# Schedule of the weight-sum spill steps across the attention head loop

A Trainium2 kernel in Tile, reviewed for correctness before it was run.

## The reference

~~~python
import math
import jax, jax.numpy as jnp
from jax import lax
import numpy as np
D_MODEL = 1024
BATCH = 1
SEQ = 512
DEPTH = 1
CHUNK = 64
LEFT_CHUNKS = 8
BAND = LEFT_CHUNKS + 1
N_HEADS = 16
HEAD_DIM = 64
D_ATTN = N_HEADS * HEAD_DIM
MAX_REL = 128
D_RNN = D_MODEL
N_RG_BLOCKS = 16
RG_BLOCK = D_RNN // N_RG_BLOCKS
CONV_W = 4
RG_C = 8.0
D_FF = ((8 * D_MODEL // 3 + 255) // 256) * 256
IN_COLS = 3 * D_ATTN + 2 * D_RNN + 2 * D_MODEL
EPS = 1e-6
NEG_INF = -1e30
kernel_name = "hybrid_chunked_attn_rglru_gated_block"
def rmsnorm(x, g):
    xf = x.astype(jnp.float32)
    var = jnp.mean(xf * xf, axis=-1, keepdims=True)
    return (xf * lax.rsqrt(var + EPS) * g.astype(jnp.float32)).astype(x.dtype)
def rel_bias_band(table):
    i = jnp.arange(CHUNK)[:, None]
    m = jnp.arange(BAND * CHUNK)[None, :]
    dist = i - m + LEFT_CHUNKS * CHUNK
    idx = jnp.clip(dist, -MAX_REL, MAX_REL) + MAX_REL
    return table[:, idx]
def chunked_band_attention(q, k, v, rel_table):
    B, S, _ = q.shape
    nc = S // CHUNK
    q = q.reshape(B, nc, CHUNK, N_HEADS, HEAD_DIM)
    k = k.reshape(B, nc, CHUNK, N_HEADS, HEAD_DIM)
    v = v.reshape(B, nc, CHUNK, N_HEADS, HEAD_DIM)
    pad = jnp.zeros((B, LEFT_CHUNKS, CHUNK, N_HEADS, HEAD_DIM), k.dtype)
    kp = jnp.concatenate([pad, k], axis=1)
    vp = jnp.concatenate([pad, v], axis=1)
    kb = jnp.concatenate([kp[:, j:j + nc] for j in range(BAND)], axis=2)
    vb = jnp.concatenate([vp[:, j:j + nc] for j in range(BAND)], axis=2)
    scale = 1.0 / math.sqrt(HEAD_DIM)
    s = jnp.einsum('bnqhd,bnkhd->bhnqk', q, kb).astype(jnp.float32) * scale
    s = s + rel_bias_band(rel_table).astype(jnp.float32)[None, :, None, :, :]
    key_chunk = jnp.arange(nc)[:, None] - LEFT_CHUNKS + (jnp.arange(BAND * CHUNK)[None, :] // CHUNK)
    valid = key_chunk >= 0
    s = jnp.where(valid[None, None, :, None, :], s, NEG_INF)
    p = jax.nn.softmax(s, axis=-1).astype(v.dtype)
    o = jnp.einsum('bhnqk,bnkhd->bnqhd', p, vb)
    return o.reshape(B, S, D_ATTN)
def causal_depthwise_conv(x, w, b):
    S = x.shape[1]
    xp = jnp.pad(x, ((0, 0), (CONV_W - 1, 0), (0, 0)))
    y = sum(xp[:, j:j + S] * w[j] for j in range(CONV_W))
    return y + b
def rg_lru(x, w_r, b_r, w_i, b_i, lam):
    B, S, D = x.shape
    xb = x.reshape(B, S, N_RG_BLOCKS, RG_BLOCK)
    r = jax.nn.sigmoid(jnp.einsum('bsnd,nde->bsne', xb, w_r).reshape(B, S, D) + b_r)
    i = jax.nn.sigmoid(jnp.einsum('bsnd,nde->bsne', xb, w_i).reshape(B, S, D) + b_i)
    log_a = -RG_C * r.astype(jnp.float32) * jax.nn.softplus(-lam.astype(jnp.float32))
    a = jnp.exp(log_a)
    mult = jnp.sqrt(-jnp.expm1(2.0 * log_a))
    bx = mult * (i * x).astype(jnp.float32)
    def combine(left, right):
        a1, b1 = left
        a2, b2 = right
        return a1 * a2, a2 * b1 + b2
    _, h = lax.associative_scan(combine, (a, bx), axis=1)
    return h.astype(x.dtype)
def setup_inputs(seed: int = 0) -> dict:
    key = jax.random.key(seed)
    ks = jax.random.split(key, 20)
    L = DEPTH
    def nrm(k, shape, fan_in):
        return jax.random.normal(k, shape, jnp.float32) * (fan_in ** -0.5)
    x = jax.random.normal(ks[0], (BATCH, SEQ, D_MODEL), jnp.float32)
    norm_mix_g = 1.0 + 0.05 * jax.random.normal(ks[1], (L, D_MODEL), jnp.float32)
    w_in = nrm(ks[2], (L, D_MODEL, IN_COLS), D_MODEL)
    b_merge = 0.01 * jax.random.normal(ks[3], (L, 2 * D_MODEL), jnp.float32)
    rel_table = 0.5 * jax.random.normal(ks[4], (L, N_HEADS, 2 * MAX_REL + 1), jnp.float32)
    w_attn_out = nrm(ks[5], (L, D_ATTN, D_MODEL), D_ATTN)
    conv_w = nrm(ks[6], (L, CONV_W, D_RNN), CONV_W)
    conv_b = 0.01 * jax.random.normal(ks[7], (L, D_RNN), jnp.float32)
    w_rg_r = nrm(ks[8], (L, N_RG_BLOCKS, RG_BLOCK, RG_BLOCK), RG_BLOCK)
    b_rg_r = 0.01 * jax.random.normal(ks[9], (L, D_RNN), jnp.float32)
    w_rg_i = nrm(ks[10], (L, N_RG_BLOCKS, RG_BLOCK, RG_BLOCK), RG_BLOCK)
    b_rg_i = 0.01 * jax.random.normal(ks[11], (L, D_RNN), jnp.float32)
    u = jax.random.uniform(ks[12], (L, D_RNN), jnp.float32, 0.9, 0.999)
    a0 = u ** (1.0 / RG_C)
    rg_lambda = jnp.log(a0) - jnp.log1p(-a0)
    w_rnn_out = nrm(ks[13], (L, D_RNN, D_MODEL), D_RNN)
    w_o = nrm(ks[14], (L, D_MODEL, D_MODEL), D_MODEL)
    norm_ffn_g = 1.0 + 0.05 * jax.random.normal(ks[15], (L, D_MODEL), jnp.float32)
    w_ffn_in = nrm(ks[16], (L, D_MODEL, 2 * D_FF), D_MODEL)
    w_ffn_out = nrm(ks[17], (L, D_FF, D_MODEL), D_FF)
    final_norm_g = 1.0 + 0.05 * jax.random.normal(ks[18], (D_MODEL,), jnp.float32)
    return {"x": x, "norm_mix_g": norm_mix_g, "w_in": w_in, "b_merge": b_merge,
            "rel_table": rel_table, "w_attn_out": w_attn_out, "conv_w": conv_w,
            "conv_b": conv_b, "w_rg_r": w_rg_r, "b_rg_r": b_rg_r, "w_rg_i": w_rg_i,
            "b_rg_i": b_rg_i, "rg_lambda": rg_lambda, "w_rnn_out": w_rnn_out, "w_o": w_o,
            "norm_ffn_g": norm_ffn_g, "w_ffn_in": w_ffn_in, "w_ffn_out": w_ffn_out,
            "final_norm_g": final_norm_g}
def reference(x, norm_mix_g, w_in, b_merge, rel_table, w_attn_out, conv_w, conv_b,
              w_rg_r, b_rg_r, w_rg_i, b_rg_i, rg_lambda, w_rnn_out, w_o,
              norm_ffn_g, w_ffn_in, w_ffn_out, final_norm_g):
    h = x
    splits = [D_ATTN, 2 * D_ATTN, 3 * D_ATTN, 3 * D_ATTN + D_RNN,
              3 * D_ATTN + 2 * D_RNN, 3 * D_ATTN + 2 * D_RNN + D_MODEL]
    for l in range(DEPTH):
        xn = rmsnorm(h, norm_mix_g[l])
        u = jnp.einsum('bsd,de->bse', xn, w_in[l])
        q, k, v, xr, gr, ga, gb = jnp.split(u, splits, axis=-1)
        ya = chunked_band_attention(q, k, v, rel_table[l]) @ w_attn_out[l]
        xc = causal_depthwise_conv(xr, conv_w[l], conv_b[l])
        hr = rg_lru(xc, w_rg_r[l], b_rg_r[l], w_rg_i[l], b_rg_i[l], rg_lambda[l])
        yb = (hr * jax.nn.gelu(gr)) @ w_rnn_out[l]
        gates = jax.nn.sigmoid(jnp.concatenate([ga, gb], axis=-1) + b_merge[l])
        g_a, g_b = jnp.split(gates, 2, axis=-1)
        h = h + (g_a * ya + g_b * yb) @ w_o[l]
        hn = rmsnorm(h, norm_ffn_g[l])
        gu = hn @ w_ffn_in[l]
        g, up = jnp.split(gu, 2, axis=-1)
        h = h + (jax.nn.silu(g) * up) @ w_ffn_out[l]
    return rmsnorm(h, final_norm_g)
_drawn_inputs = setup_inputs
def setup_inputs(seed=0):
    import zlib
    import numpy as np
    out = dict(_drawn_inputs(seed))
    spreads = {}
    factors = {'norm_mix_g': 2.9,
     'b_merge': 25.827,
     'conv_b': 3.199,
     'b_rg_r': 38.212,
     'b_rg_i': 34.542,
     'norm_ffn_g': 4.39}
    for name, (base, spread) in spreads.items():
        noise = np.random.default_rng([zlib.crc32(name.encode()), seed]).standard_normal(out[name].shape)
        drawn = base * np.exp(spread * noise) if base else spread * noise
        out[name] = __import__('jax').numpy.asarray(drawn.astype(out[name].dtype))
    for name, factor in factors.items():
        out[name] = (out[name] * factor).astype(out[name].dtype)
    return out
~~~

## The kernel before

This version deadlocked:

~~~text
DeadlockException: Deadlock detected!
Tile h0_4565 (needed by I-4569, InstDMACopy from kernel.py::839) is waiting for a slot of tag 'z' of pool 'z' (bufs=4); all of that tag's slots are held by zb0_438, zb2_439, zb4_440, zb6_441.
Tile spill_fg2_3737 (needed by I-3738, InstDMACopy from kernel.py::495) is waiting for a slot of tag 'big2' of pool 'rnn' (bufs=1); all of that tag's slots are held by aT4_3598.
Tile po_ya4_4420 (needed by I-4431, InstMatmult from kernel.py::62) is waiting for a slot of tag 'mm' of pool 'ps' (bufs=4); all of that tag's slots are held by po_ya0_4246, po_ya1_4295, po_ya2_4334, po_ya3_4385.
Tile whl_ya6_0_4423 (needed by I-4424, InstActivation from kernel.py::66) is waiting for a slot of tag 'whl' of pool 'wp' (bufs=4); all of that tag's slots are held by whl_ya0_4_4144, whl_ya2_4_4254, whl_ya4_0_4337, whl_ya4_4_4342.
Tile raw_t2_1_4578 (needed by I-4579, InstDMACopy from kernel.py::790) is waiting for a slot of tag 'raw' of pool 'wp' (bufs=3); all of that tag's slots are held by raw_t2_0_4573, raw_ya6_0_4421, raw_ya6_4_4426.
If the tiles on a line above must be live at the same time, raise bufs= for their tag or give some of them another tag.
  line 1324, in kernel: with tile.TileContext(nc, schedule_with_timeline_sim=True) as tc:
~~~

Parts that the change does not touch are left out, as marked.

~~~python
from contextlib import ExitStack
import concourse.bass as bass
import concourse.tile as tile
from concourse import mybir
from concourse._compat import with_exitstack
from concourse.masks import make_identity
F32 = mybir.dt.float32
F32R = mybir.dt.float32r
AF = mybir.ActivationFunctionType
ALU = mybir.AluOpType
PSUM = bass.MemoryType.PSUM
P = 128
D = 1024
S = 512
KT = D // P
NT = S // P
HEADS = 16
HD = 64
DFF = 2816
FT = DFF // P
MAXREL = 128
EPS = 1e-6
NEG = -1e30
GELU_C = 0.7978845608028654
GELU_A = 0.044715
C_Q, C_K, C_V, C_XR, C_GR, C_GA, C_GB = (i * D for i in range(7))
V_CW, V_CB, V_BR, V_BI, V_LAM, V_BM, V_GF = 0, 32, 40, 48, 56, 64, 80
NV = 88
CW = 256
@with_exitstack
def block_kernel(ctx: ExitStack, tc: tile.TileContext, x, norm_mix_g, w_in, b_merge, rel_table,
# ... lines 32 to 35 left out
    def pool_of(name, bufs=1, side="left"):
        return tc.tile_pool(name=name, bufs=bufs, side=side, reuse_waits="tile")
# ... lines 38 to 41 left out
    top.tile([P, 120], F32, name="top_fill")
    cp = ctx.enter_context(pool_of("cp"))
    cp.tile([P, 40], F32, name="cp_fill")
# ... lines 45 to 52 left out
    ps = ctx.enter_context(tc.tile_pool(name="ps", bufs=2, space=PSUM, reuse_waits="tile"))
    rg_stack = ExitStack()
    rgp = rg_stack.enter_context(tc.tile_pool(name="rg", bufs=1, space=PSUM, reuse_waits="tile"))
    dr = ctx.enter_context(tc.tile_pool(name="dr", bufs=1, space=bass.MemoryType.DRAM))
    def f(ap):
        return ap.bitcast(F32)
    def mm_tile(name, tag="mm"):
        return ps.tile([P, S], F32, tag=tag, bufs=4 if tag == "mm" else 2, name=name)
# ... lines 61 to 104 left out
    def load(name, k):
# ... lines 106 to 113 left out
        raw = pl.tile([P, n, wide], F32, tag="raw", bufs=bufs, name=f"raw_{name}_{k}")
# ... lines 115 to 125 left out
    def weight_sums(name):
# ... lines 127 to 133 left out
        s21, s34 = (sums_room.tile([P, 2, 4, P], F32, tag=tag, bufs=1, name=f"{tag}_{name}")
# ... lines 135 to 142 left out
        for group in ((("a11", a11), ("a12", a12)), (("s2", s2), ("s1", s1)), (("s3", s3), ("s4", s4)), (("a22", a22),)):
# ... lines 144 to 147 left out
            o = pl.tile([P, len(group), 2, 4, P], F32R, tag=tag, bufs=bufs, name=f"whl_{name}_{group[0][0]}")
# ... lines 149 to 156 left out
    def prefetch(n):
        while len(made) < min(n, len(chunks), index.get(barrier[0], len(chunks))):
# ... lines 159 to 165 left out
            for k in range(0, kts, step):
# ... lines 167 to 170 left out
                if (name, k) in homes:
                    pl, tag, bufs, each = homes[name, k]
                    for i in range(0, n_, each):
                        hl = pl.tile([P, 2, each, wide], F32R, tag=tag, bufs=bufs, name=f"whl_{name}_{k + i}")
# ... lines 175 to 177 left out
                hl = wp.tile([P, 2, n_, wide], F32R, tag="whl", bufs=4, name=f"whl_{name}_{k}")
# ... lines 179 to 202 left out
    def block_product(name, i, right, c):
        w = weights(name)
        p = ps.tile([P, 256], F32, tag="mm", bufs=4, name=f"p_{name}")
        q = (ss, ps)[i % 2].tile([P, 2, 256], F32, tag="st"[i % 2], bufs=2, name=f"q_{name}")
        a, b = (tg_.tile([P, 2, 256], F32, tag="tg", name=f"keep{n}_{name}") for n in "ab")
# ... lines 208 to 223 left out
    xt = [nm.tile([P, D], F32, name=f"x{t}") for t in range(NT)]
    for t in range(2):
        sp.dma_start(out=xt[t][:], in_=x[t * P:(t + 1) * P, :])
    idle = tg_.tile([P, S], mybir.dt.bfloat16, tag="tg", name="idle")
    dve.memset(idle[:], 0.0)
    busy = ps.tile([P, S], F32, tag="mm", bufs=4, name="busy")
    for _ in range(16):
        pe.matmul(busy[:], idle[:, 0:P], idle[:], start=True, stop=True)
    gm_r = nm.tile([8, P], F32, name="gm_r")
    act.dma_start(out=gm_r[:], in_=norm_mix_g.rearrange("(t p) -> t p", p=P))
    ident = cp.tile([P, P], F32, name="ident")
    make_identity(nc, ident[:])
    eps_t = cp.tile([P, 1], F32, name="eps_t")
    dve.memset(eps_t[:], EPS)
    warm = cp.tile([P, 1], F32, name="warm")
# ... lines 239 to 244 left out
    wrg_raw = nm.tile([P, 8, P], F32, name="wrg_raw")
# ... lines 246 to 250 left out
    vr = nm.tile([NV, P], F32, name="vr")
# ... lines 252 to 255 left out
    tab = nm.tile([HEADS, 2 * MAXREL + 1], F32, name="tab")
    act.dma_start(out=tab[:], in_=rel_table)
    def rstd(ssq, name):
        sd = cp.tile([P, 1], F32, tag="sd", bufs=4, name=f"sd_{name}")
        act.activation(sd[:], ssq, AF.Sqrt, bias=eps_t[:], scale=1.0 / D)
        rs = cp.tile([P, 1], F32, tag="rs", bufs=4, name=f"rs_{name}")
        dve.reciprocal(rs[:], sd[:])
        return rs
    def scaled(pl, src, ssq, name, t):
        rs = rstd(ssq[t], f"{name}{t}")
        xsc = pl.tile([P, D], F32, tag="xs", bufs=2, name=f"xs_{name}{t}")
        dve.tensor_scalar(xsc[:], src[t][:], rs[:, 0:1], None, ALU.mult)
        return xsc, rs
    def turned(xs, jp, g, dst, half, name, whole_of=None):
        pt = ps.tile([P, 2, 256], F32, tag="t", bufs=2, name=f"pt_{name}{half}_{jp}")
# ... lines 271 to 287 left out
    def features(pl, tag, name):
        t = pl.tile([P, KT, 2, S], F32R, tag=tag, name=name)
        return t, [t[:, k] for k in range(KT)]
    ssq = []
    def squares(t):
        junk = nm.tile([P, D], F32, tag="junk", bufs=1, name=f"junk{t}")
        q = cp.tile([P, 1], F32, tag="ssq", bufs=4, name=f"ssq{t}")
        act.activation(junk[:], xt[t][:], AF.Square, accum_out=q[:])
        ssq.append(q[:])
    gm_p = ps.tile([P, S], F32, tag="t", bufs=2, name="gm_p")
    pe.transpose(gm_p[:, 0:8], gm_r[:], ident[0:8, 0:8])
    gm = cp.tile([P, 8], F32, name="gm")
# ... lines 300 to 317 left out
    vp = ps.tile([P, S], F32, tag="t", bufs=2, name="vp")
    pe.transpose(vp[:, 0:NV], vr[:], ident[0:NV, 0:NV])
    vc = cp.tile([P, NV], F32, name="vc")
    dve.tensor_copy(vc[:], vp[:, 0:NV])
    hb = cp.tile([P, 40], F32, name="hb")
# ... lines 323 to 327 left out
    ext = nm.tile([HEADS, 640], F32, tag="junk", bufs=1, name="ext")
    ext_d = dr.tile([HEADS, 640], F32, name="ext_d")
# ... lines 330 to 332 left out
    def bias_tile(h):
        b = aw.tile([P, S], F32, tag="bias", bufs=2, name=f"bias{h}")
# ... lines 335 to 340 left out
    def softplus_neg():
        lam = vc[:, V_LAM:V_LAM + 8]
        al = cp.tile([P, 8], F32, name="sp_al")
        act.activation(al[:], lam, AF.Abs)
        e = cp.tile([P, 8], F32, name="sp_e")
        act.activation(e[:], al[:], AF.Exp, scale=-1.0)
        e2 = cp.tile([P, 8], F32, name="sp_e2")
        dve.tensor_scalar(e2[:], e[:], 2.0, None, ALU.add)
        r = cp.tile([P, 8], F32, name="sp_r")
        dve.reciprocal(r[:], e2[:])
        s = cp.tile([P, 8], F32, name="sp_s")
        dve.tensor_mul(s[:], e[:], r[:])
        s2 = cp.tile([P, 8], F32, name="sp_s2")
        pool.tensor_mul(s2[:], s[:], s[:])
        poly = cp.tile([P, 8], F32, name="sp_p")
# ... lines 356 to 362 left out
        neg = cp.tile([P, 8], F32, name="sp_n")
        dve.tensor_scalar(neg[:], lam, -1.0, 0.0, ALU.mult, ALU.max)
        dve.scalar_tensor_tensor(neg[:], poly[:], 2.0, neg[:], ALU.mult, ALU.add)
        sp2 = cp.tile([P, 8], F32, name="sp2")
        dve.tensor_scalar(sp2[:], neg[:], 2.0, None, ALU.mult)
        sp4 = cp.tile([P, 8], F32, name="spm4")
# ... lines 369 to 371 left out
    wrg = rw2.tile([P, 2, 8, P], F32R, bufs=1, name="wrg")
# ... lines 373 to 380 left out
    def rnn_conv(j, po_xr):
        def tap(w):
            return vc[:, V_CW + 8 * w + j:V_CW + 8 * w + j + 1]
        xc = rw.tile([P, S], F32, tag="xc", name=f"xc{j}")
# ... lines 385 to 387 left out
        xch = rw2.tile([P, 2, S], F32R, tag="xch", name=f"xch{j}")
# ... lines 389 to 391 left out
    def rnn_gelu(j, po_gr):
        g = rw.tile([P, S], F32, tag="g", name=f"g{j}")
# ... lines 394 to 398 left out
    def rnn_gates(j, xc, xch, g):
        pos = rgp.tile([P, 2, S], F32, tag="rg", bufs=1, name=f"rg{j}")
# ... lines 401 to 405 left out
        tr, ti = (rw.tile([P, S], F32, tag=f"gt{n}", bufs=(2, 3)[n], name=f"gt{j}_{n}") for n in range(2))
# ... lines 407 to 410 left out
        if j % 2 == 0:
            u_pairs.append(rw.tile([P, 2, S], F32, tag="u", bufs=2, name=f"u{j}"))
# ... lines 413 to 416 left out
        a = rw.tile([P, S], F32, tag="a", bufs=3, name=f"a{j}")
# ... lines 418 to 421 left out
    def big(n, shape, dtype, name):
        return rnp.tile(shape, dtype, tag=f"big{n}", bufs=1, name=name)
# ... lines 424 to 451 left out
    zs = [zp.tile([P, 2, S], F32, tag="z", name=f"zb{j}") for j in range(0, KT, 2)]
# ... lines 453 to 456 left out
    def drams(name):
        return [dr.tile([P, 2, S], F32, name=f"{name}_{n}") for n in range(4)]
# ... lines 459 to 484 left out
    def spill_of(w, u, pl, tag, bufs):
        name, unit, to = {id(w_v): ("v", units_v, sums_v), id(w_o): ("o", units_o, sums_o)}.get(id(w), ("f", units, sums_d))
        r = [pl.tile([P, 2, S], F32, tag=tag, bufs=bufs, name=f"spill{name}{u}_{n}")[:] for n in range(4)]
        return spill(w, unit[u], to[u], r, w is w_o)
    first_sums = {name: [dr.tile([P, 2, 4, P], F32, name=f"sums_{name}_{n}") for n in range(2)] for name in ahead_names}
# ... lines 490 to 522 left out
    ss = ctx.enter_context(tc.tile_pool(name="ss", bufs=2, space=PSUM, reuse_waits="tile"))
# ... lines 524 to 530 left out
    def q_tile(pr):
        po = mm_tile(f"po_q{pr}")
        project(po, weights(f"qk{pr}"), 0, xnT)
        q = qk_pool(pr).tile([P, 2, S], F32R, tag="qk", bufs=3, name=f"q{pr}")
# ... lines 535 to 540 left out
    def k_tile(pr):
        po = mm_tile(f"po_k{pr}")
        project(po, weights(f"qk{pr}"), 1, xnT)
        kh = qk_pool(pr).tile([P, 2, S], F32R, tag="qk", bufs=3, name=f"kh{pr}")
        kl = qk_pool(pr).tile([P, 2, S], F32R, tag="qk", bufs=3, name=f"kl{pr}")
# ... lines 546 to 562 left out
    def scores(h):
# ... lines 564 to 568 left out
        if h + 1 < HEADS:
            biases.append(bias_tile(h + 1))
        bias = biases[h]
        lsum = cp.tile([P, NT], F32, tag="lsum", bufs=2, name=f"l{h}")
        nmax = cp.tile([P, NT], F32, tag="nmax", bufs=2, name=f"m{h}")
        rl = cp.tile([P, NT], F32, tag="rl", bufs=2, name=f"rl{h}")
        prob = [aw2.tile([P, (qb + 1) * P], F32, tag=f"p{qb}", name=f"p{h}_{qb}") for qb in range(NT)]
        banks = [ss.tile([P, S], F32, tag="s", bufs=2, name=f"s{h}_{i}") for i in range(2)] + [mm_tile(f"s{h}_2")]
        scs = [banks[0][:, 0:P], banks[0][:, P:3 * P], banks[1][:, 0:3 * P], banks[2][:]]
        for qb in range(NT):
            w = (qb + 1) * P
            qs = q[:, e, qb * P:(qb + 1) * P]
            pe.matmul(scs[qb], qs, kh[:, e, 0:w], start=True, stop=False)
            pe.matmul(scs[qb], qs, kl[:, e, 0:w], start=False, stop=True)
        with tc.high_priority(offset=400):
            for qb in range(NT):
                w = (qb + 1) * P
                dve.tensor_tensor_reduce(prob[qb][:], scs[qb], bias[:, S - w:S], -1.0, 3e38, ALU.add, ALU.min, nmax[:, qb:qb + 1])
                exp = act.activation(prob[qb][:], prob[qb][:], AF.Exp, bias=nmax[:, qb:qb + 1], scale=-1.0, accum_out=lsum[:, qb:qb + 1])
                if qb:
                    at = slice(qb if qb > 1 else 0, qb + 1)
                    inverse = dve.reciprocal(rl[:, at], lsum[:, at])
            for qb in range(NT):
                pool.tensor_scalar(prob[qb][:], prob[qb][:], rl[:, qb:qb + 1], 1.0, ALU.mult, ALU.mult)
        anchors[:] = [exp, inverse]
        if h + 1 < HEADS:
            tc.keep_in_program_order(masked(biases[h + 1]))
        return prob
    def transposed(h, prob):
        pp = [aw2.tile([P, 2, S], F32R, tag="pt", bufs=4, name=f"pp{h}_{i}") for i in range(3)]
        pt = [mm_tile(f"pT{h}_{i}", ("t", "t", "mm")[i]) for i in range(3)]
        for qb in range(NT):
            for kb in range(qb + 1):
                at = qb - min(kb, 2) if kb < 3 else 2
                pe.transpose(pt[min(kb, 2)][:, at * P:(at + 1) * P], prob[qb][:, kb * P:(kb + 1) * P], ident[:])
        for i, n in enumerate((512, 384, 384)):
            split(pp[i][:, 0, 0:n], pp[i][:, 1, 0:n], pt[i][:, 0:n])
        return pp
    aT = []
    aT_pairs = []
    oacc = []
    def weigh(h, pp):
        pr, e = divmod(h, 2)
        own, other = halves(e)
        if e == 0:
            oacc.append(tg_.tile([P, S], F32, tag="tg", name=f"oacc{pr}"))
        acc = oacc[pr]
        po = mm_tile(f"o{h}")
        for kb in range(NT):
            i, lo, n = ((0, 0, 512), (1, 0, 384), (2, 0, 256), (2, 256, 128))[kb]
            st = vs[pr // 4][kb][:, pr % 4, 2 * e:2 * e + 2].rearrange("p a d -> p (a d)")
            for part in range(2):
                pe.matmul(po[:, S - n:S], st, pp[i][:, part, lo:lo + n], start=kb == 0 and part == 0, stop=kb == NT - 1 and part == 1)
        act.activation(acc[own, :], po[other, :], AF.Copy)
        dve.tensor_add(acc[own, :], po[own, :], acc[own, :])
        if e == 1:
            outputs.append(pr)
    outputs = []
    def output():
        if not outputs:
            return
        pr = outputs.pop()
        if pr % 2 == 0:
            aT_pairs.append(big(pr // 2, [P, 2, 2, S], F32R, f"aT{pr}"))
        o = aT_pairs[-1][:, pr % 2]
        split(blocks(o[:, 0]), blocks(o[:, 1]), backwards(oacc[pr][:]))
        aT.append(o)
    za_tiles = []
    def gate_a(j):
        if j % 2 == 0:
            za = aw.tile([P, 2, S], F32, tag="v", bufs=8, name=f"za{j}")
            za_tiles.append(za)
            ta.extend(za[:, c] for c in range(2))
        gate(0, j)
    laid = ("q1 k1 | q2", "k2 |", "q3 |", "k3 |", "q4 |", "k4 |", "q5 |", "k5 |",
            "q6 | g0", "k6 |", "g1 | q7", "k7 |", "g2 | g3", "g4 |", "g5 | g6", "g7 |")
    kinds = {"q": q_tile, "k": k_tile, "g": gate_a}
    def project_all(names):
        for n in names.split():
            kinds[n[0]](int(n[1:]))
    lo_half, hi_half = slice(0, 256), slice(256, S)
    sources = {"b11": (0, 0), "b21": (1, 0), "b22": (1, 1), "t1": 0, "t2": 1, "t3": 2, "t4": 3}
    wv, xv32, xv = {}, {}, {}
    def wv_part(name, u):
        n = sources[name]
        raw = wp.tile([P, 2, S], F32, tag="raw", bufs=3, name=f"raw_v{name}_{u}")
        sp.dma_start(out=raw[:], in_=sums_v[u][n][:] if name[0] == "t" else square(w_v, units_v[u][n[0]], n[1]))
        hl = wp.tile([P, 2, 2, S], F32R, tag="whl", bufs=4, name=f"whl_v{name}_{u}")
        split_pair(hl, raw[:])
        wv[name, u] = hl
    def blocks_v(name):
        for u in range(2):
            wv_part(name, u)
    def xn_block(which, part):
        i, j = int(which[0]) - 1, int(which[1]) - 1
        return f(xnT_all[:, 4 * j:4 * j + 4, part, (lo_half, hi_half)[i]])
    def xv_sum(name):
        o = xv32[name] = aw.tile([P, 4, 256], F32, tag="v", bufs=8, name=f"xv32_{name}")
        o = o[:]
        add, sub = "tensor_add", "tensor_sub"
        if name in ("s1", "s3"):
            (first_, a_), (then, b_) = (("add", "21"), ("add", "22")) if name == "s1" else (("add", "11"), ("sub", "21"))
            getattr(dve, add if then == "add" else sub)(o, xn_block(a_, 1), xn_block(b_, 1))
            dve.tensor_add(o, o, xn_block(a_, 0))
            getattr(dve, add if then == "add" else sub)(o, o, xn_block(b_, 0))
        elif name == "s2":
            dve.tensor_sub(o, xv32["s1"][:], xn_block("11", 0))
            dve.tensor_sub(o, o, xn_block("11", 1))
        else:
            dve.tensor_sub(o, xn_block("12", 0), xv32["s2"][:])
            dve.tensor_add(o, o, xn_block("12", 1))
    def xv_split(n, name):
        o = xv[name] = big(n, [P, 2, 4, 256], F32R, f"xv_{name}")
        split(o[:, 0], o[:, 1], xv32[name][:])
    def xv_at(name, u, k, part, tok):
        if name[0] == "s":
            return xv[name][:, part, 2 * u + k, tok]
        i, j = int(name[1]) - 1, int(name[2]) - 1
        return xnT[4 * j + 2 * u + k][:, part, i * 256 + tok.start:i * 256 + tok.stop]
    def v_multiply(a, b, banks, start, tokens=range(2)):
        for i in tokens:
            tok = slice(i * P, (i + 1) * P)
            for u in range(2):
                w = wv[b, u]
                for k in range(2):
                    mm3(banks[i][:], xv_at(a, u, k, 0, tok), xv_at(a, u, k, 1, tok), w[:, 0, k], w[:, 1, k],
                        start and u == 0 and k == 0, u == 1 and k == 1, parts=True)
    def by_heads(ap):
        return ap.rearrange("p (a b d) -> p a b d", a=4, b=2)
    def v_of(gr, t):
        v = aw.tile([P, 4, 4, HD], F32R, tag="v", bufs=8, name=f"v{gr}_{t}")
        vs.setdefault(gr, {})[t] = v
        return v
    kept = {}
    def v_keep(gr, t, bank):
        at = gr, t // 2
        if at not in kept:
            kept[at] = aw.tile([P, 2, S], F32, tag="qk", bufs=3, name=f"kept{gr}_{t}")
        act.activation(kept[at][:, t % 2], bank[:], AF.Copy)
    def v_split(gr, t, src):
        v = v_of(gr, t)
        split(v[:, :, 0::3], v[:, :, 1:3], by_heads(src))
    def v_finish(gr, t, bank):
        whole = kept[gr, t // 2][:, t % 2]
        dve.tensor_add(whole, bank[:], whole)
        v_split(gr, t, whole)
    for j in range(KT):
        if j in (1, 3):
            at_once(spill_of(w_o, j // 2, aw, "v", 8))
        if j in (4, 5, 6, 7):
            xv_sum(("s1", "s2", "s4", "s3")[j - 4])
        if j == 6:
            blocks_v("b11")
        if j == 7:
            blocks_v("b21")
        po = mm_tile(f"po_yb{j}")
        project(po, weights(f"yb{j - j % 2}", 1 if j < 6 else 0), j % 2, rnn)
        dve.scalar_tensor_tensor(zB[j], zB[j], 1.0, po[:], ALU.add, ALU.mult)
    with tc.manual_schedule(engines={mybir.EngineType.PE}):
        chain, second = ([mm_tile(f"pv_{tag}{i}", tag) for i in range(2)] for tag in ("mm", "t"))
        fifth = [ss.tile([P, S], F32, tag="s", bufs=2, name=f"pv_s{i}") for i in range(2)]
        for n, name in enumerate(("s1", "s2", "s4", "s3")):
            if n < 2:
                xv_split(n, name)
        v_multiply("a11", "b11", chain, True)
        for i in range(2):
            v_keep(0, i, chain[i])
        blocks_v("t1")
        v_multiply("a12", "b21", second, True)
        for i in range(2):
            v_finish(0, i, second[i])
        blocks_v("t2")
        xv_split(2, "s4")
        v_multiply("s1", "t1", fifth, True)
        for i in range(2):
            v_keep(1, 2 + i, fifth[i])
        blocks_v("b22")
        xv_split(3, "s3")
        v_multiply("s2", "t2", chain, False)
        for i in range(2):
            v_keep(1, i, chain[i])
        blocks_v("t3")
        v_multiply("s4", "b22", fifth, False)
        for i in range(2):
            v_finish(1, i, fifth[i])
        blocks_v("t4")
        v_multiply("s3", "t3", chain, False, (0,))
        v_finish(1, 2, chain[0])
        prob = scores(0)
        v_multiply("s3", "t3", chain, False, (1,))
        v_finish(1, 3, chain[1])
        weights("qk1", 0)
        for i in range(2):
            v_multiply("a22", "t4", chain, False, (i,))
            v_split(0, 2 + i, chain[i][:])
    def spills():
        r = [big(n, [P, 2, 2, S], F32, f"spill_a{n}") for n in (2, 3)]
        yield from spill(w_ffn_out, units[0], sums_d[0], [r[n // 2][:, n % 2] for n in range(4)], True)
    spilling = [spills()] + [spill_in(name, 2 + n % 2) for n, name in enumerate(ahead_names)]
    steps_at = {1: (0,), 3: (0,), 4: (0,), 5: (0,), 6: (0, 1), 7: (2, 1), 8: (1,), 9: (2,), 10: (2,),
                11: (3,), 12: (4,), 13: (3,), 14: (3, 4), 15: (4,)}
    with tc.manual_schedule(engines={mybir.EngineType.PE}):
        for h in range(HEADS):
            pp = transposed(h, prob)
            if h + 1 < HEADS:
                prob = scores(h + 1)
            for n in steps_at.get(h, ()):
                next(spilling[n], None)
            before, after = laid[h].split("|")
            with tc.issue_after(anchors[0].ins), tc.issue_after(anchors[1].ins):
                output()
                project_all(before)
                weigh(h, pp)
                project_all(after)
    output()
    aw2_stack.close()
    wo_stack, wop = opened("wo", 4)
    mT_all, mT = features(xnp, "xn", "mT")
    wo = {}
    def wo_part(name, src):
        raw = wp.tile([P, 2, S], F32, tag="raw", bufs=3, name=f"raw_{name}")
        sp.dma_start(out=raw[:], in_=src)
        u = int(name[-1])
        if name[:-2] in ("b22", "t1"):
            pl, tag, bufs = (aw, "v", 8) if name[0] == "b" else ((qkp, aw)[u], "qk", 3)
            hi, lo = (pl.tile([P, 2, S], F32R, tag=tag, bufs=bufs, name=f"whl_{name}_{part}") for part in ("hi", "lo"))
            split(hi[:], lo[:], raw[:])
            wo[name] = (hi, lo)
            return
        pl = wp if name[:-2] == "t2" else wop
        hl = pl.tile([P, 2, 2, S], F32R, tag="whl", bufs=4, name=f"whl_{name}")
        split_pair(hl, raw[:])
        wo[name] = (hl[:, 0], hl[:, 1])
    def blocks_wo(name):
        n = sources[name]
        for u in range(2):
            wo_part(f"{name}_{u}", sums_o[u][n][:] if name[0] == "t" else square(w_o, units_o[u][n[0]], n[1]))
    def m_at(tile_, at):
        return mT_all[:, 2 * tile_:2 * tile_ + 2, :, at]
    def m32(which, u):
        half, tile_ = int(which[0]) - 1, int(which[1]) - 1
        return za_tiles[2 * u + tile_][:, :, (lo_half, hi_half)[half]]
    def m_sum(name, u):
        op, out, a, b = {"s1": (dve.tensor_add, "22", "21", "22"), "s2": (dve.tensor_sub, "22", "22", "11"),
                         "s4": (dve.tensor_sub, "12", "12", "22"), "s3": (dve.tensor_sub, "21", "11", "21")}[name]
        op(m32(out, u), m32(a, u), m32(b, u))
    homes_m = {"a11": (0, lo_half), "a12": (1, lo_half), "a22": (1, hi_half), "s1": (0, hi_half), "s2": (0, lo_half),
               "s4": (1, lo_half), "s3": (0, hi_half)}
    m_parts = {(name, u): m_at(2 * u + i, at) for name, (i, at) in homes_m.items() for u in range(2)}
    def m_split(name, u):
        o = m_parts[name, u]
        split(o[:, :, 0], o[:, :, 1], m32({"s1": "22", "s2": "22", "s4": "12", "s3": "21"}[name], u))
    for j in range(KT):
        if j in (1, 2, 3, 5):
            blocks_wo(("b11", "b21", "b22", 0, "t1")[j - 1])
        py = mm_tile(f"po_ya{j}")
        project(py, weights(f"ya{j - j % 2}"), j % 2, aT)
        dve.scalar_tensor_tensor(ta[j], ta[j], 1.0, py[:], ALU.add, ALU.mult)
        dve.tensor_add(ta[j], ta[j], zB[j])
        at = lo_half if j % 4 < 2 else slice(0, S)
        split(mT[j][:, 0, at], mT[j][:, 1, at], ta[j][:, at])
        if j == 4:
            act.activation(warm[:], ta[4][:, 0:1], AF.Sqrt, scale=0.0, bias=eps_t[:])
        if j % 4 == 3:
            m_sum("s1", j // 4)
            m_split("s1", j // 4)
            for name in ("s2", "s4", "s3"):
                m_sum(name, j // 4)
    ht = [zp.tile([P, D], F32, tag="z", name=f"h{t}") for t in range(NT)]
    for t in range(NT):
        act.dma_start(out=ht[t][:], in_=x[t * P:(t + 1) * P, :])
    blocks_wo("t2")
    h_tags = {(2, 0): (ss, "s", 2), (3, 0): (ss, "s", 2), (0, 0): (ps, "t", 2), (1, 0): (ps, "t", 2),
              (0, 1): (ps, "mm", 4), (1, 1): (ps, "mm", 4)}
    bank = {}
    def bank_of(t, cc):
        if (t, cc) not in bank:
            pl, tag, bufs = h_tags[t, cc]
            bank[t, cc] = pl.tile([P, S], F32, tag=tag, bufs=bufs, name=f"po_h{t}_{cc}")
        return bank[t, cc]
    def h_multiply(a, b, half, cc, start, tokens=range(2), us=range(2)):
        for u in us:
            x, w = m_parts[a, u], wo[f"{b}_{u}"]
            for i in tokens:
                tok = slice(i * P, (i + 1) * P)
                for k in range(2):
                    mm3(bank_of(2 * half + i, cc)[:], x[:, k, 0, tok], x[:, k, 1, tok], w[0][:, k], w[1][:, k],
                        start and u == 0 and k == 0, u == 1 and k == 1, parts=True)
    def h_read(half, cc, into, tokens=range(2)):
        for i in tokens:
            hs = ht[2 * into[0] + i][:, into[1] * S:(into[1] + 1) * S]
            dve.scalar_tensor_tensor(hs, bank_of(2 * half + i, cc)[:], 0.5, hs, ALU.mult, ALU.add)
    hsq, q2s = [], {}
    def square_h(t, cc):
        if t not in q2s:
            q2s[t] = cp.tile([P, 2], F32, tag="hsq2", bufs=2, name=f"hsq2_{t}")
        junk = tg_.tile([P, S], F32, tag="tg", name=f"hj{t}_{cc}")
        act.activation(junk[:], ht[t][:, cc * S:(cc + 1) * S], AF.Square, accum_out=q2s[t][:, cc:cc + 1])
    def summed_h(t):
        q = cp.tile([P, 1], F32, tag="ssq", bufs=4, name=f"hsq{t}")
        dve.tensor_reduce(q[:], q2s[t][:], mybir.AxisListType.X, ALU.add)
        sd = cp.tile([P, 1], F32, tag="sd", bufs=4, name=f"sd_ffn{t}")
        act.activation(sd[:], q[:], AF.Sqrt, bias=eps_t[:], scale=1.0 / D)
        return sd
    def scaled_h(t, sd):
        rs = cp.tile([P, 1], F32, tag="rs", bufs=4, name=f"rs_ffn{t}")
        dve.reciprocal(rs[:], sd[:])
        o = x32p.tile([P, D], F32, tag="xs", bufs=2, name=f"xs_ffn{t}")
        dve.tensor_scalar(o[:], ht[t][:], rs[:, 0:1], None, ALU.mult)
        return o
    def finish_h(t, cc):
        h_read(t // 2, cc, (t // 2, cc), (t % 2,))
        square_h(t, cc)
    first_w = {}
    def first_tile(pl, tag, bufs, low, keys, srcs):
        name = "_".join(keys[0])
        raw = wp.tile([P, 2, 4, P], F32, tag="raw", bufs=3, name=f"raw_{name}")
        for i, src in enumerate(srcs):
            sp.dma_start(out=raw[:, i], in_=src)
        o = pl.tile([P, 2, 2, 4, P], F32R, tag=tag, bufs=bufs, name=f"whl_{name}")
        act.activation(o[:, :, 0], raw[:], AF.Copy)
        low.tensor_sub(o[:, :, 1], raw[:], f(o[:, :, 0]))
        for i, key in enumerate(keys):
            first_w[key] = o[:, i]
    def first_block(name, half, kh):
        col = chunks[index[name]][1][0][1] + half * P
        return w_ffn_in[kh * S:(kh + 1) * S, col:col + P].rearrange("(k p) e -> p k e", p=P)
    def first_a1(name):
        first_tile(wp, "whl", 4, pool, ((name, "a11"), (name, "a12")), [first_block(name, 0, kh) for kh in range(2)])
    def first_pair(key, of, pl=None, bufs=4):
        at = ("s2", "s1", "s3", "s4", "a22").index(key)
        names = ahead_names[2 * of:2 * of + 2]
        first_tile(pl or wp, "whl", bufs, dve, [(name, key) for name in names],
                   [first_block(name, 1, 1) if key == "a22" else first_sums[name][at // 2][:, at % 2] for name in names])
    written = ExitStack()
    written.enter_context(tc.manual_schedule(
        engines={mybir.EngineType.PE}))
    h_multiply("a11", "b11", 1, 0, True)
    for u in range(2):
        m_split("s2", u)
    h_read(1, 0, (0, 0))
    blocks_wo("t3")
    h_multiply("a12", "b21", 0, 0, True)
    for t in range(2):
        finish_h(t, 0)
    for u in range(2):
        m_split("s4", u)
    blocks_wo("t4")
    h_multiply("s1", "t1", 0, 1, True)
    h_read(0, 1, (1, 1))
    for u in range(2):
        m_split("s3", u)
    first_a1(ahead_names[0])
    first_a1(ahead_names[1])
    h_multiply("s2", "t2", 1, 0, False)
    h_read(1, 0, (0, 1))
    first_a1(ahead_names[2])
    first_a1(ahead_names[3])
    for t in range(2):
        h_multiply("s4", "b22", 0, 1, False, (t,))
    aw_stack.close()
    qk_stack.close()
    rnn_stack.close()
    hn_stack, hnp = opened("hnT", 1, "right")
    sums_stack, sums_room = opened("sums", 1, "right")
    x32_stack, x32p = opened("x32", 1, "right")
    bl = {at: hnp.tile([P, 2, 4, 256], F32R, name=f"hn{at[0]}{at[1]}") for at in ((0, 0), (1, 0), (1, 1))}
    x32 = [x32p.tile([P, 2, S], F32, name=f"x32_{i}") for i in range(4)]
    def f_at(k, half):
        return x32[k // 2][:, k % 2, half * 256:half * 256 + 256]
    def hn_at(k, part, half):
        return bl[k // 4, half][:, part, k % 4] if (k // 4, half) in bl else None
    finish_h(0, 1)
    sd = [summed_h(0)]
    finish_h(1, 1)
    xs = [scaled_h(0, sd[0])]
    xs.append(scaled_h(1, summed_h(1)))
    h_multiply("s3", "t3", 1, 0, False, us=(0,))
    h_multiply("s3", "t3", 1, 0, False, (0,), us=(1,))
    h_read(1, 0, (1, 1), (0,))
    for jp in (0, 2):
        turned(xs, jp, gf, hn_at, 0, "ffn", f_at)
    h_multiply("s3", "t3", 1, 0, False, (1,), us=(1,))
    square_h(2, 1)
    h_read(1, 0, (1, 1), (1,))
    square_h(3, 1)
    first_pair("s4", 0, sums_room, 1)
    first_pair("s4", 1, x32p, 1)
    h_multiply("a22", "t4", 1, 0, False, (0,))
    turned(xs, 4, gf, hn_at, 0, "ffn", f_at)
    finish_h(2, 0)
    h_multiply("a22", "t4", 1, 0, False, (1,), us=(0,))
    turned(xs, 6, gf, hn_at, 0, "ffn", f_at)
    xs = [scaled_h(2, summed_h(2))]
    h_multiply("a22", "t4", 1, 0, False, (1,), us=(1,))
    finish_h(3, 0)
    xs.append(scaled_h(3, summed_h(3)))
    wo_stack.close()
    xn_stack.close()
    acp = ctx.enter_context(pool_of("act", 13))
    bt_stack, btp = opened("bt")
    act2 = []
    def act_tile(j):
        o = acp.tile([P, 2, S], F32, tag="act", name=f"act{j}")
        act2.append(o)
        return o
    def swiglu_gate(pg, j):
        tg = tg_.tile([P, S], F32, tag="tg", name=f"tf{j}")
        act.activation(tg[:], pg[:], AF.Silu)
        return tg
    def sums(name):
        t = acp.tile([P, 4, 256], F32, tag="act", name=f"sum_{name}")
# ... lines 981 to 988 left out
    firsts = {name: (ps.tile([P, 256], F32, tag="mm", bufs=4, name=f"p_{name}"),
                     acp.tile([P, 4, 256], F32, tag="act", name=f"c_{name}")) for name in ahead_names}
# ... lines 991 to 998 left out
    def of_pair(key):
        both = []
        def at(n):
            if n % 2 == 0:
                both[:] = [ss.tile([P, 2, 256], F32, tag="s", bufs=2, name=f"q_{key}_{ahead_names[n]}")]
# ... lines 1004 to 1008 left out
    def right_sum(t):
        o = btp.tile([P, 2, 4, 256], F32R, name=f"bt{len(bt)}")
# ... lines 1011 to 1081 left out
    def split_act(i):
        o = act2[i]
        hi, lo = (acp.tile([P, 2, S], F32R, tag="act", bufs=13, name=f"act_{part}{i}") for part in ("hi", "lo"))
# ... lines 1085 to 1090 left out
    def fo_part(name, src):
        raw_pl, bufs = raw_rooms[parts_made[0] % len(raw_rooms)]
        raw = raw_pl.tile([P, 2, S], F32, tag="raw", bufs=bufs, name=f"raw_{name}")
# ... lines 1094 to 1096 left out
        hl = pl.tile([P, 2, 2, S], F32R, tag=tag, bufs=bufs, name=f"whl_{name}")
# ... lines 1098 to 1105 left out
    def spill_last():
        def blank(n):
            pl, bufs = (sc, 1) if n == 3 else (wp, 3)
            return pl.tile([P, 2, S], F32, tag="raw", bufs=bufs, name=f"spill_last_{n}")
# ... lines 1110 to 1125 left out
    for j in range(4, FT, 2):
# ... lines 1127 to 1131 left out
        g, u = (sc.tile([P, 4, 256], F32, tag=f"c{w}", name=f"c_{w}{j}") for w in "gu")
# ... lines 1133 to 1147 left out
    g_fin = op.tile([P, D], F32, bufs=1, name="g_fin")
    act.dma_start(out=g_fin[:], in_=final_norm_g.partition_broadcast(P))
    osq = [cp.tile([P, 4], F32, name=f"osq{t}") for t in range(NT)]
    def out_norm(t, parts):
        part = cp.tile([P, 1], F32, tag="part", bufs=2, name=f"part{t}")
# ... lines 1153 to 1158 left out
    def h_norm(t, part, i):
        sd = cp.tile([P, 1], F32, tag="sd", bufs=4, name=f"osd{t}")
        act.activation(sd[:], osq[t][:, i:i + 1], AF.Sqrt, bias=part[:], scale=1.0 / D)
        rs = cp.tile([P, 1], F32, tag="rs", bufs=4, name=f"ors{t}")
# ... lines 1163 to 1168 left out
    quarter = {(t, cc): pl.tile([P, S], F32, tag=tag, bufs=bufs, name=f"po_out{t}_{cc}") for (t, cc), (pl, tag, bufs) in c_tags.items()}
# ... lines 1170 to 1183 left out
    def act_part(name, u):
        src = sum_of[name, u] if name[0] == "s" else part_of(name, u)
        o = op.tile([P, 2, 2, 256], F32R, tag="act", bufs=8, name=f"x_{name}{u}")
        split_pair(o, src)
        acts[name, u] = o
    def act_sum(name, u):
        if name == "s1":
            if u % 2 == 0:
                s_tiles.append(acp.tile([P, 2, 2, 256], F32, tag="act", bufs=13, name=f"s_{u}"))
# ... lines 1193 to 1240 left out
    def squared(cc, t, i, at):
        junk = op.tile([P, S], F32, tag="junk", bufs=2, name=f"oj{t}_{i}")
# ... lines 1243 to 1248 left out
    with tc.manual_schedule(engines={mybir.EngineType.PE, mybir.EngineType.DVE, mybir.EngineType.Activation}):
# ... lines 1250 to 1292 left out
        rest = ps.tile([P, CW], F32, tag="mm", bufs=4, name="po_rest")
# ... lines 1294 to 1308 left out
_INS = ["x", "norm_mix_g", "w_in", "b_merge", "rel_table", "w_attn_out", "conv_w", "conv_b", "w_rg_r", "b_rg_r",
        "w_rg_i", "b_rg_i", "rg_lambda", "w_rnn_out", "w_o", "norm_ffn_g", "w_ffn_in", "w_ffn_out", "final_norm_g"]
def kernel(**inputs):
# ... lines 1312 to 1316 left out
    for name in _INS:
# ... lines 1318 to 1321 left out
        args.append(nc.dram_tensor(f"in_{name}_dram", a.shape, mybir.dt.from_np(a.dtype), kind="ExternalInput").ap())
    args.append(nc.dram_tensor("out_0_dram", (S, D), F32, kind="ExternalOutput").ap())
# ... lines 1324 to 1328 left out
~~~

## The change

The previous build deadlocked over slots while weight-sum spills and attention outputs shared the `big` tags. This version thins the spill work in the last heads. Generator 3 advances in heads 11, 12 and 13, and heads 14 and 15 are left to the attention outputs. Tag `big3` should then be free for the `aT6` pair, so that the `ya` products can finish and release `aT4`.

~~~diff
--- before.py
+++ after.py
@@ -765,9 +765,9 @@
         r = [big(n, [P, 2, 2, S], F32, f"spill_a{n}") for n in (2, 3)]
         yield from spill(w_ffn_out, units[0], sums_d[0], [r[n // 2][:, n % 2] for n in range(4)], True)
     spilling = [spills()] + [spill_in(name, 2 + n % 2) for n, name in enumerate(ahead_names)]
     steps_at = {1: (0,), 3: (0,), 4: (0,), 5: (0,), 6: (0, 1), 7: (2, 1), 8: (1,), 9: (2,), 10: (2,),
-                11: (3,), 12: (4,), 13: (3,), 14: (3, 4), 15: (4,)}
+                11: (3,), 12: (3,), 13: (3,)}
     with tc.manual_schedule(engines={mybir.EngineType.PE}):
         for h in range(HEADS):
             pp = transposed(h, prob)
             if h + 1 < HEADS:
~~~

## The check

The check is the build for the chip, then a run in the instruction-level simulator with its race detector on. The run must end, and the outputs must be finite and agree with the reference within bounds. The ways it can end:

A. it passes
B. a data race: two accesses to the same memory (SBUF, PSUM or DRAM) that nothing orders, a PSUM bank conflict among them
C. a semaphore race: a wait that different increments can meet, or an increment or clear that is not ordered with a wait and can change what the wait sees
D. deadlock or hang: instructions wait on each other for ever, whether the build finds the cycle, the simulator stops, or the run times out
E. NaN or inf turns up in an output or on the way
F. wrong values: finite, but they differ from the reference by more than the check allows
G. a read of memory that was never written or still holds another tile's data, or an access out of bounds
H. the build refuses the kernel: no space, an operand or instruction that the hardware rules do not allow, or a check of the builder such as low-precision accumulation
I. the chip stops the program with an error

## The review, before the run

**What the change does.** `spilling` holds five generators: `spills()` and one `spill_in(name, 2 + n % 2)` for each of the ahead names. There are at least four names, because `first_a1(ahead_names[3])` indexes the fourth. The old table advanced them as follows:
- Generator 0 at heads 1, 3, 4, 5, 6.
- Generator 1 at 6, 7, 8.
- Generator 2 at 7, 9, 10.
- Generator 3 at 11, 13, 14.
- Generator 4 at 12, 14, 15.

The new table gives generator 3 the heads 11, 12, 13. Generator 4 appears nowhere. A Python generator that is never advanced emits no instruction.

**The old deadlock.** `output()` pops pair 4 at head 10, so `aT4` takes `big2` before generator 3 asks for it at head 11. `spill_fg2` must then wait until all eight `ya` products have read `aT4`.

The report shows `po_ya0` to `po_ya3` open and `whl_ya0_4` still held. The products therefore stopped somewhere in k = 4..7. `aT4` has its slot, so the missing operand is most likely `aT6` in `big3`. In code order the tile just before `aT6` in that tag is generator 4's, first written at head 12. If that spill was held up behind `spill_fg2`, the cycle closes.

With generator 4 gone, `big3` passes from generator 2's tile (last step at head 10) to `aT6` at head 14. The `ya` products can finish, `aT4` is released, and `spill_fg2` loads late. `spill_fg2` still queues behind `aT4` in `big2`. Most of `spill_in` is not shown, so a second cycle cannot be fully excluded.

**Who writes `first_sums`.** This is the place that deserves the least trust. The DRAM tiles are declared for every ahead name: `first_sums = {name: [dr.tile(...) for n in range(2)] for name in ahead_names}`. The visible producers are the `spill_in` generators, one per name.

The consumer is unchanged. `first_pair(key, of)` takes `names = ahead_names[2 * of:2 * of + 2]` and loads `first_sums[name][at // 2][:, at % 2]` for each. `first_pair("s4", 1, x32p, 1)` has `at` = 3. It therefore reads half 1 of `first_sums[ahead_names[2]][1]` and of `first_sums[ahead_names[3]][1]`.

The first of these has a writer, generator 3. The second has none in any shown line. The other sum keys of the same pair need that fourth name as well. No shown code drains `spilling` afterwards, and `next(spilling[n], None)` acts only on the listed entries.

The load is `sp.dma_start(out=raw[:, i], in_=src)`, from a DRAM tile without a first write. Either the build or simulator rejects that read, or it delivers the NaN fill.

**Checked and found safe.**
- Generators 0, 1 and 2 keep their five, three and three steps, so `sums_d[0]` and the first two names' sums are unaffected.
- Generator 3 keeps three steps in the same order. Its load, compute and store depend on tracked tiles, so a late slot delays them without a race.
- `spill_fg2` may load late, but its steps all come before `rnn_stack.close()` in code order. The pools use `reuse_waits="tile"`, so later tiles in that space wait for it.
- PSUM tags, bank counts and matmul start/stop flags are untouched. `mm` stays at four slots, and `t` and `s` at two each.
- PE order in the head loop is unchanged, since no PE instruction is seen to depend on the table.
- Shapes and dtypes are untouched.

**Weighing.** The slot cycle appears broken by removing the tile ahead of `aT6`, but the same removal takes away the only visible producer of the fourth name's sums. The likely first failure is the read of those unwritten DRAM sums. It could be reported as NaN instead, and a remaining slot wait on `big2` is the other serious candidate.

Chances: A 4%, B 1%, C 1%, D 22%, E 21%, F 3%, G 43%, H 4%, I 1%.

Forecast: G.

## The result

The version produced NaN or inf.

~~~text
NonfiniteError: sums_fu2_1_485 has 65536 nan elements, 100%
~~~

## The repair

A later version passed the same check. Against the failing version:

~~~diff
--- before.py
+++ after.py
@@ -760,19 +760,19 @@
         weights("qk1", 0)
         for i in range(2):
             v_multiply("a22", "t4", chain, False, (i,))
             v_split(0, 2 + i, chain[i][:])
     def spills():
         r = [big(n, [P, 2, 2, S], F32, f"spill_a{n}") for n in (2, 3)]
         yield from spill(w_ffn_out, units[0], sums_d[0], [r[n // 2][:, n % 2] for n in range(4)], True)
     spilling = [spills()] + [spill_in(name, 2 + n % 2) for n, name in enumerate(ahead_names)]
     steps_at = {1: (0,), 3: (0,), 4: (0,), 5: (0,), 6: (0, 1), 7: (2, 1), 8: (1,), 9: (2,), 10: (2,),
-                11: (3,), 12: (3,), 13: (3,)}
+                9: (2, 3), 10: (2,), 11: (3,), 12: (3, 4), 13: (), 14: (4,), 15: (4,)}
     with tc.manual_schedule(engines={mybir.EngineType.PE}):
         for h in range(HEADS):
             pp = transposed(h, prob)
             if h + 1 < HEADS:
                 prob = scores(h + 1)
             for n in steps_at.get(h, ()):
                 next(spilling[n], None)
             before, after = laid[h].split("|")
             with tc.issue_after(anchors[0].ins), tc.issue_after(anchors[1].ins):
~~~

## Why

**The fault.** The changed table line `11: (3,), 12: (3,), 13: (3,)}` never names index 4 of `spilling`. That list is `[spills()] + [spill_in(name, 2 + n % 2) for n, name in enumerate(ahead_names)]`, so index 4 is the generator of `ahead_names[3]`. A Python generator that is never advanced emits no instruction.

**Which name this is.** The earlier deadlock report has `spill_fg2_3737` waiting on tag `big2`. By `2 + n % 2`, `fg2` therefore has an even `n`. Generators 1, 2 and 3 (n = 0, 1, 2) all keep steps in the failing table, and the tile named in the message is `fu2`'s. So `fu2` is n = 3, generator 4.

**The arithmetic of the message.** A tile of `first_sums` is `[P, 2, 4, P]`, which is 131072 elements. `first_pair` loads `first_sums[name][at // 2][:, at % 2]`, which is 128 × 4 × 128 = 65536 elements. The message reports 65536 NaN elements, 100%, on `sums_fu2_1`: one half-tile read with every element NaN.

The first call in code order that reaches that tile is `first_pair("s4", 1, x32p, 1)`. There `at` is 3, so it reads half 1 of the tile with index 1, and `names` is `ahead_names[2:4]`. The DRAM tile had no writer and still held the simulator's NaN fill.

**What became of the deadlock.** `weigh` appends pair 4 in head 9, and `output()` writes `aT4` into `big2` in head 10. In both the deadlocked and the failing version generator 3 starts at head 11. The waiter `spill_fg2` therefore comes after the holder `aT4` in code order, and the `ya` products that read `aT4` come after the head loop. The failing version kept this order, yet it built and ran as far as the NaN. That wait alone was therefore not the cycle; the cycle also needed generator 4's steps, or generator 3's later ones at heads 13 and 14.

**The repair.** The new line repeats keys 9 and 10, and in a Python dict literal the later value stands. The effective table is 9: (2, 3), 10: (2,), 11: (3,), 12: (3, 4), 14: (4,), 15: (4,).
- `12: (3, 4)`, `14: (4,)` and `15: (4,)` remove the NaN. Generator 4 again gets three steps, as many as generators 1 and 2, so `fu2`'s sums are written before they are read. This cures the fault rather than silencing the check.
- `9: (2, 3)` moves generator 3's start ahead of `aT4`. Generator 1, the earlier user of `big2`, has its last step at head 8. `spill_fg2` then takes `big2` before `aT4` and has its last step at head 12. `aT4` now waits for the spill, and no spill step is seen to need `aT4`. This part does not touch the NaN. Generator 3's steps, moved from heads 11, 13 and 14 to 9, 11 and 12, are the whole difference from the table that deadlocked, so this move let generator 4 return.
- The repeated `10: (2,)` and `13: ()` have no effect.

**Not settled.** The body of `spill_in` is left out, so how generator 4 closed the old cycle is not shown. Restoring generator 4 while generator 3 still starts at head 11 is not run, apart from the original table, which deadlocked. Only PE is held to program order in that part, so the trapping read could have been another key's half of the same tile.

## On a chip

It would do harm. By the code, the load would bring whatever bytes lay in that DRAM tile into the `fu2` weight products, giving wrong FFN values. No code shown checks for this; what such memory holds on a chip is not shown, and the NaN itself comes from the simulator's fill.

## The review in hindsight

The review found the cause. It saw that generator 4 appears nowhere in the table, and that `first_pair("s4", 1, x32p, 1)` reads index 1, half 1, of a fourth name with no writer. It also judged rightly that the slot cycle was broken although `spill_fg2` still queued behind `aT4`.

It chose letter G where the result was E. The step was: "Either the build or simulator rejects that read, or it delivers the NaN fill." It left this open and then gave rejection 43% against 21%.

The code leaned the other way. The tiles come from `dr.tile([P, 2, 4, P], F32, name=f"sums_{name}_{n}")` in a pool with `bufs=1`, each under its own name. No line shown gives them bytes of an earlier tile. Memory never written is filled with NaN, and the first thing that did object was the check for non-finite values.

## What to carry to other kernels

When steps of a hand-placed generator schedule are removed or moved, count the steps of each generator before and after, and find the remaining writer of every buffer that its consumers still read. A deadlock that vanishes because a producer that is still needed vanished is not repaired; here the freed slot came at the price of sums that were never stored. To break a slot cycle, first try moving the producer ahead of the tile that holds its slot, as the passing version did with generator 3 at head 9. In a schedule written as a Python dict, look for repeated keys, since only the last value counts.
